# A change to a kernel

A Trainium2 kernel in raw Bass. Each change is traced through the code before it is run; then its result is given, and at the end why.

## The inputs

From the reference program:

~~~python
D_MODEL = 1024
BATCH = 1
SEQ = 256
DEPTH = 1
CTX_LEN = 256
GRID_W = 64
A_CHUNK = 2 * GRID_W
A_WIDTH = D_MODEL
A_GROUPS = 8
A_GROUP_DIM = A_WIDTH // A_GROUPS
GLA_HEADS = 4
GLA_DK = D_MODEL // 2
GLA_DV = D_MODEL
GLA_HEAD_K = GLA_DK // GLA_HEADS
GLA_HEAD_V = GLA_DV // GLA_HEADS
GLA_GATE_RANK = 16
GLA_TAU = 16.0
GLA_CHUNK = 64
N_EXPERTS = 16
N_EXPERT_GROUPS = 4
EXPERTS_PER_GROUP = N_EXPERTS // N_EXPERT_GROUPS
TOP_K = 2
D_EXPERT = 3 * D_MODEL // 2
MOE_BLOCK = 128
EPS = 1e-6
IN_SIZES = (2 * A_WIDTH, GLA_DK, GLA_DK, GLA_DV, GLA_DV, GLA_GATE_RANK, GLA_GATE_RANK, 2 * D_MODEL)
IN_COLS = sum(IN_SIZES)
DEPTH_2 = 2
CHUNK = 64
DN_HEADS = 8
DN_DK = 128
DN_DV = 128
DN_WIDTH = DN_HEADS * DN_DK
CONV_K = 4
SA_HEADS = 8
SA_HD = 128
SA_WIDTH = SA_HEADS * SA_HD
IDX_HEADS = 8
IDX_HD = 64
TOPK_MAX = 256
Q_BLOCK = 128
XA_HEADS = 4
XA_HD = 256
XA_WIDTH = XA_HEADS * XA_HD
N_MEM = 256
ROPE_THETA = 500000.0
ROPE_DIV = 4
N_BRANCH = 3
NORM_EPS = 1e-6
def setup_inputs(seed=0):
    out = dict(first_inputs(seed))
    for name, value in second_inputs(seed + 1).items():
        if name != "x":
            out[name + "_2"] = value
    return out
def setup_inputs(seed=0):
    import zlib
    import numpy as np
    out = dict(_drawn_inputs(seed))
    spreads = {}
    factors = {'g_norm1': 2.859,
     'b_gate2': 3.742,
     'gla_norm_g': 5.618,
     'sgu_ln_g': 8.0,
     'sgu_ln_b': 5.76,
     'sgu_b': 6.18,
     'b_branch': 8.0,
     'norm_mem_2': 8.0,
     'dn_norm_2': 13.623,
     'norm_final_2': 8.02,
     'g_norm2': 3.353,
     'b_router': 2.779,
     'norm_ffn_2': 5.645}
    for name, (base, spread) in spreads.items():
        noise = np.random.default_rng([zlib.crc32(name.encode()), seed]).standard_normal(out[name].shape)
        drawn = base * np.exp(spread * noise) if base else spread * noise
        out[name] = __import__('jax').numpy.asarray(drawn.astype(out[name].dtype))
    for name, factor in factors.items():
        out[name] = (out[name] * factor).astype(out[name].dtype)
    return out
~~~

## The kernel

This version passes the check below. Parts that the changes do not touch are left out, as marked.

~~~python
import numpy as np
import concourse.bass as bass
from concourse import mybir
from contextlib import ExitStack
F32 = mybir.dt.float32
F32R = mybir.dt.float32r
I32 = mybir.dt.int32
AF = mybir.ActivationFunctionType
OP = mybir.AluOpType
AX = mybir.AxisListType
ACT_SETS = [{AF.Exp, AF.Tanh}, {AF.Tanh, AF.Sigmoid}, {AF.Tanh, AF.Silu, AF.Sin}, {AF.Tanh, AF.Gelu_apprx_tanh}, {AF.Ln}, {AF.Sqrt}]
ANY_SET = {AF.Copy, AF.Identity, AF.Square, AF.Abs, AF.Relu}
T = 256
KT = 8
# ... lines 15 to 24 left out
def constants():
    p, f = np.meshgrid(np.arange(128), np.arange(128), indexing="ij")
    m = {"one": p >= 0, "eye": p == f, "le": p <= f, "ge": p >= f, "lt": p < f, "gt": p > f}
    small = np.zeros((128, 128), np.float32)
# ... lines 29 to 37 left out
        self.sem, self.count, self.used, self.at = sem, count, False, 0
def flat(waits):
    for w in waits:
        if isinstance(w, Tok):
            yield w
        elif w is not None:
            yield from flat(w)
def latest(waits):
    return max((w.at for w in flat([waits])), default=0)
class Stream:
    def __init__(self, sem):
        self.sem, self.q, self.at = sem, [], 0
    def do(self, fn, *waits, tok=None, ns=100):
        t, ws = tok or Tok(), list(flat(waits))
# ... lines 52 to 54 left out
        t.at = self.at = max(self.at, latest(ws) + 60) + ns
# ... lines 56 to 59 left out
        for _, _, t in self.q:
# ... lines 61 to 75 left out
        self.t, self.free = t, []
class Part:
    def __init__(self, hi, lo):
        self.hi, self.lo, self.tok = hi, lo, {}
# ... lines 80 to 85 left out
class Lane:
    def __init__(self, *parts):
        self.parts, self.pending = list(parts), None
    def step(self):
        while self.parts:
            self.pending = next(self.parts[0], "end")
            if self.pending != "end":
                return
            self.parts.pop(0)
    def due(self):
        if callable(self.pending):
            return 0 if self.pending() else None
        return latest(self.pending)
class Program:
    NB = 6
    SLOT = 4096
    def __init__(self, nc, A, ctx):
        self.nc, self.A, self.ctx = nc, A, ctx
# ... lines 104 to 106 left out
        ctx.enter_context(nc.sbuf_tensor("arena", [128, 53200], F32))
        self.banks = [Bank(ctx.enter_context(nc.psum_tensor(f"bank{i}", [128, 512], F32))) for i in range(8)]
# ... lines 109 to 111 left out
        self.small = self.at("small", 3584, [512])
# ... lines 113 to 117 left out
        self.ONE, self.EYE = self.mask["one"], self.mask["eye"]
        self.sm = self.cst[:, 128 * len(MASKS):128 * len(MASKS) + 128]
        self.EPS = self.sm[:, 0:1]
# ... lines 121 to 123 left out
        self.lanes = []
    def sem(self, n):
        return self.ctx.enter_context(self.nc.semaphore(n))
    def at(self, name, off, shape, dt=F32):
        return self.nc.alloc_sbuf_tensor_at(name, [128] + shape, dt, offset=BASE + 4 * off)
    def col(self, n, i=0, k=1):
        return self.pf[:, COL[n] + i:COL[n] + i + k]
    def mm(self, out, l, r, start, stop, *w):
        k = 1 if l.dtype == F32R else 4
        return self.pe.do(lambda e: e.matmul(out, l, r, start=start, stop=stop, skip_group_check=True), *w,
                          ns=max(k * r.free_size(), (k + 1) // 2 * l.free_size()) / 2.4)
# ... lines 135 to 137 left out
    def af(self, out, i, func, *w, bias=0.0, scale=1.0, accum=None):
        ns = 93 * (1 + (not isinstance(scale, float)) + (not isinstance(bias, float))) + 0.83 * i.free_size()
        if func not in ANY_SET:
            if not any(func in s for s in self.sets):
                self.sets, ns = [s for s in ACT_SETS if func in s], ns + 1283
            self.sets = [s for s in self.sets if func in s]
        return self.act.do(lambda e: e.activation(out, i, func, bias=bias, scale=scale, accum_out=accum), *w, ns=ns)
    def acp(self, out, i, *w):
        return self.act.do(lambda e: e.copy(out, i), *w, ns=80 + 0.83 * i.free_size())
    def tt(self, out, a, b, op, *w, on=None):
        s = on or self.dve
        return s.do(lambda e: e.tensor_tensor(out, a, b, op), *w, ns=70 + 1.04 * out.free_size() * (1 if s is self.dve else 2))
    def ts(self, out, a, s1, s2, o1, o2, *w, on=None):
        s = on or self.dve
        if s2 is None:
            return s.do(lambda e: e.tensor_scalar(out, a, s1, None, o1), *w, ns=130 + 0.8 * out.free_size())
        return s.do(lambda e: e.tensor_scalar(out, a, s1, s2, o1, o2), *w, ns=130 + 0.8 * out.free_size())
    def stt(self, out, a, s, b, o1, o2, *w, rev1=False):
        return self.dve.do(lambda e: e.scalar_tensor_tensor(
            out=out, in0=a, scalar=s, in1=b, op0=o1, op1=o2, reverse1=rev1), *w, ns=130 + 1.04 * out.free_size())
    def cp(self, out, i, *w, on=None):
        return (on or self.dve).do(lambda e: e.tensor_copy(out, i), *w, ns=70 + 0.52 * out.free_size())
    def rcp(self, out, i, *w):
        return self.dve.do(lambda e: e.reciprocal(out, i), *w, ns=70 + 6.3 * out.free_size())
# ... lines 162 to 167 left out
    def dma(self, q, out, src, sem, count, *w):
        t = q.do(lambda e: e.dma_start(out, src).then_inc(sem, 16), *w, tok=Tok(sem, count), ns=60)
        t.at = self.bus = max(self.bus, t.at + 1500) + out.free_size() * out.shape[0] * 4 / 360
        return t
    def load(self, out, src, *w, q=None):
        self.nload += 1
        return self.dma(q or self.sp, out, src, self.sem(f"load{self.nload}"), 16, *w)
    def add_slot(self, i, off, *free):
        s = Slot(self.at(f"slot{i}", off, [self.SLOT]), self.at(f"slot{i}r", off, [self.SLOT], F32R), self.sem(f"ring{i}"), i)
        self.idle.append((s, list(flat(free))))
        self.pump()
    def pump(self):
        while self.want_ and self.idle:
# ... lines 181 to 186 left out
            for view, src in parts:
                s.n += 16
                t = self.dma(self.sp, view(s.t), src, s.sem, s.n, free)
# ... lines 190 to 193 left out
    def release(self, key, *read):
        s, _ = self.held.pop(key)
# ... lines 196 to 212 left out
        part.tok[k] = [th, tl]
    def bank(self):
# ... lines 215 to 218 left out
    def call(self, fn):
        self.todo.append(("call", fn))
# ... lines 221 to 225 left out
    def step(self):
        for t in self.todo:
# ... lines 228 to 233 left out
            s, ld = self.held[t[1]]
# ... lines 235 to 239 left out
        elif t[0] == "plain":
            s, ld = self.held[t[1]]
# ... lines 242 to 247 left out
    def unit(self, key, c0, n, xs, tm, evac, last, view=None):
        st = {}
        def part(h):
            def f(q):
# ... lines 252 to 254 left out
                for j, (xp, bk) in enumerate(zip(xs, st["b"])):
                    first = h == 0
                    for g in range(2 if tm else n // 128):
                        gs = slice(128 * g, 128 * g + 128)
                        for k in range(4):
                            kk = 4 * h + k
                            for w, v, wt in ((q.hi, xp.hi, q.th), (q.hi, xp.lo, q.th), (q.lo, xp.hi, q.tl)):
# ... lines 262 to 264 left out
                                first = False
# ... lines 266 to 275 left out
    def units(self, key, w, c0, xs, tm, evac):
        self.mixed((key, w, c0, xs, tm, evac))
    def mixed(self, *loads, load=True):
        for key, w, c0, *_ in loads if load else ():
            self.want(key, [self.block(w, c0)])
        for u in range(2):
            for key, w, c0, xs, tm, evac in loads:
                self.unit(key, 256 * u, 256, xs, tm, lambda xp, b, c, t, c0=c0, evac=evac: evac(xp, b, c0 + c, t), u == 1)
    def side_step(self, now=None):
        self.lanes = [l for l in self.lanes if l.parts]
# ... lines 286 to 289 left out
    def run(self, ratio=1):
        while self.todo:
            self.step()
            for _ in range(ratio):
                self.side_step(self.pe.at)
    @staticmethod
    def need(done, *keys):
        ready = lambda: all(k in done for k in keys)
        if not ready():
            yield ready
# ... lines 300 to 318 left out
def bc(a, n, axis):
    a = a.unsqueeze(axis)
    s = list(a.shape)
    s[axis] = n
    return a.to_broadcast(s)
def phase_a(P):
    A, Z = P.A, P.Z
    mm, tp, af, acp, tt, ts, stt, cp, rcp, fill = P.mm, P.tp, P.af, P.acp, P.tt, P.ts, P.stt, P.cp, P.rcp, P.fill
    col, sm, ONE, EYE, EPS, x = P.col, P.sm, P.ONE, P.EYE, P.EPS, P.x
    LE, GE = P.mask["le"], P.mask["ge"]
    B = P.banks
# ... lines 330 to 336 left out
    hx = Part(hx_hi, new("hx_lo", [KT, T], F32R)[0])
    hc_hi, HC = new("hc_hi", [KT, T], F32R)
    hc = Part(hc_hi, new("hc_lo", [KT, T], F32R)[0])
    ctx, CX = new("ctx", [KT, T])
    kx, QK = new("kx", [4, T])
    qx = new("qx", [4, T])[0]
    vx = new("vx", [2, 1024])[0]
    kc, KC = new("kc", [4, T])
    vc, VC = new("vc", [2, 1024])
    la, LA = new("la", [2, 4, T])
# ... lines 347 to 352 left out
    sguw, SGUW = new("sguw", [8, 128])
    sgub = new("sgub", [8, 128])[0]
    lr, LR = new("lr", [2, T])
    cs, _ = new("cs", [KT, 32])
    md0, MD = new("md0", [16, 32])
    md1, md2 = P.at("md1", MD, [16, 32]), None
    lnr = P.at("lnr", HC, [2, 1024])
    gt_tmp = HC + 2048
    gates = P.at("gates", HC, [16, T])
    bb = P.at("bb", CX, [2, 4, T])
# ... lines 363 to 366 left out
    ob = Part(P.at("ob_hi", LA, [KT, T], F32R), P.at("ob_lo", VC, [KT, T], F32R))
    m = P.at("m", LC, [KT, T])
    mp = Part(P.at("m_hi", QK, [KT, T], F32R), P.at("m_lo", LC, [KT, T], F32R))
    mod = P.small[:, 0:64]
    sqx = P.at("sqx", UU, [KT, T])
    sqc = P.at("sqc", ZV, [KT, T])
# ... lines 373 to 379 stand in the diff
    stage1 = [P.at(f"stage1{i}", WLR + 512 * i, [512]) for i in range(2)]
    l_pf = P.load(P.pf[:], A["cols"])
    l_cst = P.load(P.cst[:], A["cst"])
    l_mem = P.load(mem[:], A["memT"])
    w_mod = lambda g, i: [(lambda t: t[:, 0:4096].rearrange("p (k n) -> p k n", k=2),
                           A["w_mod"][256 * i:256 * i + 256, 2048 * g:2048 * g + 2048].rearrange("(k p) n -> p k n", p=128))]
    kv = lambda l, i: (("kv", l, i), A["w_mem_kv"][l], 512 * i, [(mem0, mem1)[l]], i >= 2, ev_kv(l))
    kv_load = lambda i, zone: P.want(("kv", 0, i), [P.block(A["w_mem_kv"][0], 512 * i)], zone)
    kv_load(0, 3)
    kv_load(1, 3)
    for i in range(3):
# ... lines 391 to 396 stand in the diff
    P.want(("mod", 0, 1), w_mod(0, 1), 30)
    f_lr = fill(wlr[:], 0.0, on=P.pool)
    f_g2 = fill(wg2[0:64, :], 0.0, on=P.pool)
# ... lines 400 to 406 stand in the diff
    c0 = af(cs[:, :, 0], col("c", 0, 8), AF.Silu, l_pf, f_cs)
    c1 = af(cs[:, :, 1], col("c_ctx", 0, 8), AF.Silu, l_pf, f_cs)
    bank_mod = B[3]
    def mod_part(g, i):
        def f(s, ld):
            t = None
            w = s[:, 0:4096].rearrange("p (k t j n) -> p k t j n", k=2, t=16, j=4)
            for k in range(2):
                for j in range(4):
                    t = mm(bank_mod.t[32 * j:32 * j + 32, :].rearrange("p (t n) -> p t n", t=16),
                           cs[:, 2 * i + k, :], w[:, k, :, j, :], i == 0 and k == 0, i == 3 and k == 1,
                           ld, c1, c0, bank_mod.free if i == 0 else None)
            mods[g] = t
            return t
        return f
    mods, modcol = {}, {}
    def mod_done(g, md, *w):
        t = P.dve.do(lambda e: e.transpose(md[:].rearrange("p t n -> p (t n)"), bank_mod.t[:, :]), mods[g], *w)
        bank_mod.free = [t]
        return t
    def rstd(src, sq, out, bank, ld):
        t = af(sq[:], src, AF.Square, ld)
        for k in range(KT):
            t2 = mm(bank.t[:, 0:T], ONE, sq[:, k, :], k == 0, k == KT - 1, t, l_cst, bank.free)
        t = af(out, bank.t[:, 0:T], AF.Sqrt, t2, bias=EPS, scale=1.0 / 1024)
        bank.free = [t]
        return rcp(out, out, t)
    def staggered(part, src, scaled, *w):
        th = {}
        for k in range(KT + 1):
            if k < KT:
                t = scaled(k)
                th[k] = [t, acp(part.hi[:, k, :], src[:, k, :], t, *w)]
            if k:
# ... lines 441 to 446 stand in the diff
    def ev_kv(l):
        def f(xp, b, c, t):
            n, j = nst[0] // 2 + 1, c // 256
# ... lines 450 to 495 stand in the diff
        j = (c - 2560) // 128
        done["k", xp is hx, j // 2] = r = acp(pa((kx if xp is hx else kc)[:, j:j + 2, :]), b[:], t, done["start"])
        return r
    def ev_v(xp, b, c, t):
        c -= 3072
        done["v", xp is hx, c // 256] = r = cp((vx if xp is hx else vc)[:, :, c:c + 256],
                                              b[:].rearrange("p (a n) -> p a n", a=2), t, done["start"])
        return r
    def ev_q(xp, b, c, t):
        j = (c - 2048) // 128
        done["q", j // 2] = r = af(pa(qx[:, j:j + 2, :]), b[:], AF.Copy, t, done["start"], scale=128 ** -0.5)
# ... lines 507 to 511 left out
    def ev_u(xp, b, c, t):
        done["u", c // 256] = r = af(pa(u[:, c // 128:c // 128 + 2, :]), b[:], AF.Gelu_apprx_tanh, t, done["gla"])
        return r
    def ev_r(xp, b, c, t):
        j = (c - 4096) // 128
        done["r", j // 2] = r = af(pa(rr[:, j:j + 2, :]), b[:], AF.Silu, t, done["gla"])
        return r
    def ev_g(xp, b, c, t):
        j = (c - 5152) // 128
        for a in range(2):
            r = af(gates[:, j + a, :], b[:, 256 * a:256 * a + 256], AF.Sigmoid, t, done["ln"], done["gla"],
                   bias=col("b_branch", j + a))
        done["g", j // 2] = r
        return r
    need = lambda *ks: P.need(done, *ks)
    def lr_part(q):
        t = None
        for r, (xp, bk) in enumerate(((hx, P.bank()), (hc, P.bank()))):
            for k in range(KT):
# ... lines 531 to 537 stand in the diff
    gl = P.at("gl", UU, [8, T])
    S16 = 1.0 / 16
    def decays(r, dst, w):
        for d in range(2):
            tmp = gtmp[:, d]
            ta, tn = [], []
            for g in range(2):
                bk = B[4 + 2 * d + g]
                for a in range(2):
                    h = 2 * g + a
                    t = mm(bk.t[:, 256 * a:256 * a + 256], wg2[32 * d:32 * d + 32, 128 * h:128 * h + 128],
                           lr[32 * d:32 * d + 32, r, :], a == 0, a == 1, done["lr", r], l_g2, bk.free if a == 0 else None)
                for a in range(2):
                    h = 2 * g + a
                    src = bk.t[:, 256 * a:256 * a + 256]
                    ta.append(af(tmp[:, h, :], src, AF.Abs, t, w, bias=col("b_gate2", 4 * d + h)))
                for a in range(2):
                    h = 2 * g + a
                    src = bk.t[:, 256 * a:256 * a + 256]
                    tn.append(ts(dst[:, d, h, :], src, col("b_gate2", 4 * d + h), 0.0, OP.add, OP.min, ta[-1], w))
                bk.free = [tn[-1]]
            t = af(tmp, tmp, AF.Exp, ta, scale=-1.0)
            t = af(tmp, tmp, AF.Ln, t, bias=ONE[:, 0:1])
            done["la", r, d] = tt(dst[:, d], dst[:, d], tmp, OP.subtract, t, tn)
            yield done["la", r, d]
            w = [w, done["la", r, d]]
    def ctx_state(d, h, i):
        e, kt = gl[:, 2 * i, :], gl[:, 2 * i + 1, :].rearrange("p (a n) -> p a n", a=2)
        L = lc[:, d, h, :]
        w = done["la", 1, d]
        t = P.dve.do(lambda s: s.tensor_tensor_scan(e, L, L, 0.0, OP.add, OP.bypass), w, gfree[i])
        if d == 0:
            t = ts(P.small[:, 64 + i:65 + i], e[:, T - 1:T], S16, None, OP.mult, None, t, gfree[i])
            t = af(e, e, AF.Exp, t, bias=P.small[:, 64 + i:65 + i], scale=-S16)
        else:
            t = tt(e, e, L, OP.subtract, t)
            t = af(e, e, AF.Exp, t, scale=S16)
        t = tt(e, e, kc[:, h, :], OP.mult, t, done["k", False, h // 2])
        bk = B[4 + i % 4]
        yield t, bk.free
        for a in range(2):
            t2 = tp(bk.t[:, 128 * a:128 * a + 128], e[:, 128 * a:128 * a + 128], t, bk.free, l_cst)
        t = acp(kt, bk.t[:, 0:256].rearrange("p (a n) -> p a n", a=2), t2, gfree[i])
        yield t
        for a in range(2):
            t2 = mm(bk.t[:, 256:512], kt[:, a, :], vc[:, a, 256 * h:256 * h + 256], a == 0, a == 1, t, bk.free,
                    done["v", False, h])
# ... lines 585 to 596 stand in the diff
        tq, tk, ti, tst = [], [], [], []
        for d in range(2):
            for c in range(2):
                b = bb[:, d, h, 128 * c:128 * c + 128]
                cc = slice(128 * c, 128 * c + 128)
                nm, pm = (sc_mid[i][:, d, h, c:c + 1] for i in range(2))
                tq.append(af(qm[d][:, cc], b, AF.Exp, done["bb"], fr, bias=nm, scale=S16))
                tk.append(af(km[d][:, cc], b, AF.Exp, done["bb"], fr, bias=pm, scale=-S16))
            ti.append(af(qi[d], bb[:, d, h, :], AF.Exp, done["bb"], fr, scale=S16))
            tst.append(af(kst[d], bb[:, d, h, 128 * d:128 * d + 128], AF.Exp, done["bb"], fr,
                          bias=sc_tot[:, d, h, d:d + 1], scale=-S16))
        wk, wq = done["k", True, h // 2], done["q", h // 2]
        mq, mk, mi, ms = [], [], [], []
        for d in range(2):
# ... lines 611 to 613 left out
            mi.append(tt(qi[d], qi[d], q, OP.mult, ti, wq))
        b4, b5, b6, b7 = B[4], B[5], B[6], B[7]
        yield mq, mk, ms, b4.free, b5.free
        for d in range(2):
            for c in range(2):
                cc = slice(128 * c, 128 * c + 128)
                t = mm(b4.t[:, 256 * d + 128 * c:256 * d + 128 * c + 128], km[d][:, cc], qm[d][:, cc], d == 0 and c == 0,
                       d == 1 and c == 1, mq[d], mk[d], b4.free)
# ... lines 622 to 627 stand in the diff
        b4.free = [t1, t3]
# ... lines 629 to 657 stand in the diff
            t_s = af(sq[j], b7.t[:, 256 * j:256 * j + 256], AF.Square, t)
        b7.free = [t_s]
        yield t_s
        for j in range(2):
            t = mm(b4.t[:, 0:T], ONE, sq[j], j == 0, j == 1, t_s, b4.free)
        rs = qi[0]
        t = af(rs, b4.t[:, 0:T], AF.Sqrt, t, bias=EPS, scale=1.0 / 256)
        b4.free = [t]
        t = rcp(rs, rs, t)
# ... lines 667 to 673 stand in the diff
    def gla():
        yield from need(("lr", 1), ("lr", 0))
        yield from decays(1, lc, [done["start"], hc.tok[KT - 1]])
        yield from decays(0, la, [done["start"], hc.tok[KT - 1]])
        done["decay"] = [done["la", r, d] for r in range(2) for d in range(2)]
        t = None
        tb = []
        for d in range(2):
            for h in range(4):
                for c in range(2):
# ... lines 684 to 690 stand in the diff
                        t = stt(bb[:, d, h, cc], bb[:, d, h, cc], P.small[:, 192 + 2 * h + c:193 + 2 * h + c], L,
                                OP.subtract, OP.subtract, t, rev1=True)
                    tb.append(t)
        yield tb
        b5 = bb[:].rearrange("p d h (c n) -> p d h c n", c=2)
        for d in range(2):
            mid, end = (63, 127) if d == 0 else (64, 0)
            ts(sc_mid[0][:, d], b5[:, d, :, :, mid], -S16, None, OP.mult, None, tb)
            ts(sc_mid[1][:, d], b5[:, d, :, :, mid], S16, None, OP.mult, None, tb)
# ... lines 700 to 721 stand in the diff
                P.split_x(ob, 2 * h + j, o[:, h, j, :], t, done["gla"])
            yield
    def sgu_side():
        yield from need("lnr", *[("zv", i) for i in range(4)])
        yield l_lnr
        st = P.small[:, 208:232].rearrange("p (a b s) -> p a b s", a=2, b=2)
        mv = P.small[:, 232:236].rearrange("p (a s) -> p a s", a=2)
        wz = [done["zv", i] for i in range(4)]
        t1 = []
        for a in range(2):
            t = [P.dve.do(lambda e, a=a, b=b: e.bn_stats(st[:, a, b, :], zv[:, a, 512 * b:512 * b + 512]), wz)
                 for b in range(2)]
            t = P.dve.do(lambda e, a=a: e.bn_aggr(mv[:, a, :], st[:, a].rearrange("p b s -> p (b s)")), t)
            t1.append(t)
        t = af(mv[:, :, 1], mv[:, :, 1], AF.Sqrt, t1, bias=EPS)
        t = rcp(mv[:, :, 1], mv[:, :, 1], t)
        tz = []
        for a in range(2):
            t2 = ts(zv[:, a, :], zv[:, a, :], mv[:, a, 0:1], mv[:, a, 1:2], OP.subtract, OP.mult, t)
            t2 = tt(zv[:, a, :], zv[:, a, :], lnr[:, 0, :], OP.mult, t2, l_lnr)
            tz.append(tt(zv[:, a, :], zv[:, a, :], lnr[:, 1, :], OP.add, t2, l_lnr))
        done["ln"] = tz
        yield from need("gla", *[("u", i) for i in range(4)])
        yield tz, [done["u", i] for i in range(4)]
        tb = []
        for i in range(4):
            bk = B[4 + i]
            for g in range(2):
                for n in range(2):
                    gg = 2 * i + g
                    t = mm(bk.t[:, 256 * g + 128 * n:256 * g + 128 * n + 128], zv[:, n, 128 * gg:128 * gg + 128],
                           sguw[:, gg, :], g == 0 and n == 0, g == 1 and n == 1, tz, l_sgu, bk.free)
            tb.append(t)
        yield tb
        for i in range(4):
            bk = B[4 + i]
            d4 = mix[:, i].rearrange("p (g n t) -> p g n t", g=2, n=2)
            t = tt(d4, bk.t[:].rearrange("p (g n t) -> p g n t", g=2, n=2), bc(sgub[:, 2 * i:2 * i + 2, :], 2, 2),
                   OP.add, tb[i], l_sgu, done["gla"])
            bk.free = [t]
            t = tt(pa(u[:, 2 * i:2 * i + 2, :]), pa(u[:, 2 * i:2 * i + 2, :]), mix[:, i], OP.mult, t, done["u", i])
            for g in range(2):
                P.split_x(sgu, 2 * i + g, u[:, 2 * i + g, :], t, tb)
# ... lines 765 to 780 stand in the diff
    P.plain("mem", mem_again)
    def late_loads():
# ... lines 783 to 790 stand in the diff
    P.modcol = modcol
    gt1 = P.small[:, 32:40]
# ... lines 793 to 799 stand in the diff
        t = mod_done(2, md0, modcol["gt1"], modcol["sh2"])
        t2 = tt(sc2[:, 0], md0[:, 0:8, 0], col("b_mod", 32, 8), OP.add, t)
        modcol["sc2"] = stt(sc2[:, 0], sc2[:, 0], 1.0, col("g_norm2", 0, 8), OP.add, OP.mult, t2)
        modcol["gt2"] = tt(gt2, md0[:, 8:16, 0], col("b_mod", 40, 8), OP.add, t)
    P.until(done, "decay")
    for i in range(2):
        P.units(f"zv{i}", w_in, 1024 + 512 * i, [hx], True, ev_zv)
        mod_load(1, i)
    for i in range(4):
# ... lines 809 to 814 stand in the diff
    P.call(mod1)
    for i in range(2):
        P.units(f"r{i}", w_in, 4096 + 512 * i, [hx], False, ev_r)
        mod_load(2, i)
    P.until(done, "ln")
    for i in range(4):
        P.units(f"g{i}", w_in, 5152 + 512 * i, [hx], False, ev_g)
        if i < 2:
            mod_load(2, 2 + i)
    P.call(mod2)
# ... lines 825 to 828 left out
    def lc_free():
        return [done["gla"]] + [sgu.tok[k] for k in range(KT)]
    def ev_b(xp, b, c, t):
# ... lines 832 to 834 left out
        t = tt(pa(m[:, j:j + 2, :]), pa(m[:, j:j + 2, :]), gb, OP.add, r, done["m", j])
        for a in range(2):
            P.split_x(mp, j + a, m[:, j + a, :], t, done["gla"])
        done["mp"] = t
        return r
    def ev_o(xp, b, c, t):
# ... lines 841 to 847 stand in the diff
    P.call(P.drain)
    for i in range(2):
        P.units(f"wa{i}", A["w_a"], 512 * i, [sgu], False, ev_a)
    for i in range(2):
        P.units(f"wb{i}", A["w_b"], 512 * i, [ob], False, ev_b)
    for i in range(2):
        P.units(f"wo{i}", A["w_o"], 512 * i, [mp], False, ev_o)
    P.gt2, P.sc2, P.modcol, P.doneA, P.doneB = gt2, sc2, modcol, done, {}
def phase_b(P):
    A, Z = P.A, P.Z
    mm, tp, af, acp, tt, ts, stt, cp, rcp, red = P.mm, P.tp, P.af, P.acp, P.tt, P.ts, P.stt, P.cp, P.rcp, P.red
    col, sm, ONE, EPS, x, B = P.col, P.sm, P.ONE, P.EPS, P.x, P.banks
    LT = P.mask["lt"]
    pa = lambda a: a.rearrange("p a t -> p (a t)")
    P.m_free = [P.x_tok[k] for k in range(KT)]
    P.modcol = list(P.modcol.values())
# ... lines 864 to 873 left out
    rs = P.at("rs", Z + 25088, [T])
# ... lines 875 to 877 left out
    P.mkv = P.at("mkv", Z + Layout2.MK, [4096])
    P.mk = P.mkv[:, 0:2048].rearrange("p (k t) -> p k t", k=KT)
    P.mv = P.mkv[:, 2048:4096].rearrange("p (a n) -> p a n", a=2)
    sq = P.at("sq", Z + 16384, [KT, T])
    br = P.small[:, 236:237]
    done = P.doneB
# ... lines 884 to 911 left out
    def route():
# ... lines 913 to 917 left out
        B[4].free = [t]
# ... lines 919 to 935 left out
        L = B[5].t[:, 0:32].rearrange("p (a b) -> p a b", a=2)
        t = red(m_[0], L, OP.max, t2)
        t = tt(prob, L, b16(m_[0]), OP.subtract, t)
        B[5].free = [t]
# ... lines 940 to 984 left out
        t2 = stt(posm, pb[:, 0:32].rearrange("p (a b) -> p a b", a=2), 1.0, am, OP.add, OP.mult, t)
        t = cp(cnt, pb[:, 32:48], t)
        B[5].free = [t]
# ... lines 988 to 1034 left out
        bk = B[3 + part]
# ... lines 1036 to 1039 left out
        bk.free = [r]
# ... lines 1041 to 1058 left out
        bk = B[6]
# ... lines 1060 to 1063 left out
        bk.free = [done["selT", e]]
# ... lines 1065 to 1067 left out
        B[5].free = [t]
# ... lines 1069 to 1091 left out
        P.call(lambda e=e: hidden(e, 0))
# ... lines 1093 to 1101 left out
        P.call(lambda e=e: combine(e))
# ... lines 1103 to 1105 left out
        P.kv_tok = P.load(P.mkv[:], A["kv"][:, 0, :], P.kv_done, done["down", 15], q=P.pool)
# ... lines 1107 to 1140 left out
    def more():
# ... lines 1142 to 1173 left out
        for n, w, j, bk, o, st in (("g", "w_eg", 0, 0, 0, True), ("g", "w_eg", 1, 0, 256, False), ("u", "w_eu", 0, 1, 0, True),
                                   ("u", "w_eu", 1, 1, 256, False), ("g", "w_eg", 2, 2, 0, True), ("u", "w_eu", 2, 2, 256, False)):
            w3 = W[:].rearrange("p (k n) -> p k n", k=8)
            ld = weights(lambda ex, w=w, j=j: A[w][bass.ds(ex, 1), :, 512 * j:512 * j + 512].rearrange(
# ... lines 1178 to 1182 left out
        for part, (g_, u_) in enumerate(((B[0].t[:], B[1].t[:]), (B[2].t[:, 0:256], B[2].t[:, 256:512]))):
# ... lines 1184 to 1191 left out
        for j in range(3):
            w3 = W[:].rearrange("p (k n) -> p k n", k=4)
            ld = weights(lambda ex, j=j: A["w_ed"][bass.ds(ex, 1), 512 * j:512 * j + 512, :].rearrange(
# ... lines 1195 to 1213 left out
        before = list(flat([done["comb", 15], [done["y", g] for g in range(4)], done["selT", 15]]))
# ... lines 1215 to 1228 left out
        B[4].free = [t]
# ... lines 1230 to 1235 left out
N_CC = 128 * len(C_MASKS) + 32
# ... lines 1237 to 1262 left out
class Layout2:
    KQ, V = (4096, 10240), (6144, 12288)
    CC, ROPE = 8192, 9152
    D, G, U, TT = 13312, 14848, 17920, 18944
    ODN, XQ = 19968, 22016
    IQ, SMT, IK, SCORE, RELU = 24064, 25088, 25344, 25600, 25984
# ... lines 1269 to 1271 left out
def small_weights(P, l, *w):
    A, Z = P.A, P.Z
# ... lines 1274 to 1279 left out
def prepare_c(P, *w):
    A, Z, L = P.A, P.Z, Layout2
    tt, ts, stt, cp, af = P.tt, P.ts, P.stt, P.cp, P.af
    cc = P.cc = P.at("cc", Z + L.CC, [N_CC])
    rope = P.rope = P.at("rope", Z + L.ROPE, [4, T])
    P.cm = {n: cc[:, 128 * i:128 * i + 128] for i, n in enumerate(C_MASKS)}
    o = 128 * len(C_MASKS)
    cs = P.ccol = {n: cc[:, o + i:o + i + 1] for i, n in enumerate(C_SMALL)}
    P.e16 = cc[:, o + 16:o + 32]
    P.l_cc = l_cc = P.load(cc[:], A["cstc"], *w, q=P.pool)
    posi = P.nc.alloc_sbuf_tensor_at("posi", [128, T], I32, offset=BASE + 4 * (Z + L.TURNS))
    l_pos = P.load(posi[:], A["positions"].partition_broadcast(128), *w, q=P.pool)
    P.wsm = [small_weights(P, 0, *w), None]
    P.hb = P.small[:, 376:424]
    P.hb_tok = ts(P.hb, P.col("b_gate_2", 0, 48), 0.5, None, OP.mult, None)
# ... lines 1295 to 1312 left out
        P.rope_tok = [t]
    P.lanes.append(Lane(tables()))
def phase_c(P, out):
    A, Z, L = P.A, P.Z, Layout2
    mm, tp, af, acp, tt, ts, stt, cp, rcp, red = P.mm, P.tp, P.af, P.acp, P.tt, P.ts, P.stt, P.cp, P.rcp, P.red
    col, sm, ONE, EYE, EPS, x, B = P.col, P.sm, P.ONE, P.EYE, P.EPS, P.x, P.banks
    LE, cm, l_cc, rope, hb = P.mask["le"], P.cm, P.l_cc, P.rope, P.hb
    pa = lambda a: a.rearrange("p a t -> p (a t)")
    at = lambda n, o, s, dt=F32: P.at(n, Z + o, s, dt)
# ... lines 1322 to 1345 left out
    rs = at("rs_", L.RELU, [T])
# ... lines 1347 to 1356 left out
        P.pe_read[i] = [P.pe_read[i], P.doneB["down", 15]]
    SW16 = list(range(16, 32)) + list(range(16))
    SW8 = list(range(8, 16)) + list(range(8)) + list(range(16, 32))
    def rotate(a, n, ci, tmp, mask_, *w):
        p = a.shape[0]
        cos, sin = (bc(rope[0:p, 2 * ci + j, :], n, 1) for j in range(2))
        t0 = P.dve.do(lambda e: e.stream_shuffle(tmp, a, mask_), *w)
        t1 = tt(tmp, tmp, sin, OP.mult, t0, P.rope_tok)
        t2 = tt(a, a, cos, OP.mult, t0, P.rope_tok)
# ... lines 1366 to 1375 left out
        B[7].free = [t]
# ... lines 1377 to 1382 left out
    def layer(l):
        done = {}
        w_in = A["w_in_2"][l]
        need = lambda *ks: P.need(done, *ks)
# ... lines 1387 to 1494 left out
        def delta(g):
# ... lines 1496 to 1631 left out
            X, Y_, W = bank
# ... lines 1633 to 1819 left out
        def wb(br, i, part, first=False, last=False):
# ... lines 1821 to 1830 left out
        P.lanes = [Lane(strengths(), delta(0), delta(1)),
                   Lane(index(), memory(0), memory(2), chosen(0), chosen(2), chosen(4), chosen(6)),
                   Lane(memory(1), memory(3), best(), chosen(1), chosen(3), chosen(5), chosen(7))]
# ... lines 1834 to 1849 left out
        P.mixed(dq(1), wb(2, 0, XA, first=True))
# ... lines 1851 to 1938 left out
    P.alog_free, P.maskb_free, P.sm_free = [], [], []
# ... lines 1940 to 1949 left out
def build(nc, A, out, stop=None):
    with ExitStack() as ctx:
        A = dict(A, kv=nc.dram_tensor("kv", (128, 2, 4096), F32, kind="Internal").ap())
        P = Program(nc, A, ctx)
# ... lines 1954 to 1998 left out
~~~

## The check

Each version is built for the chip and then run in the instruction-level simulator with its race detector on. The run must end, and the outputs must be finite and agree with the reference within bounds. A version can fail by a data race, a semaphore race, a deadlock, NaN or inf, wrong values, a read of memory that it has not written, or a refusal by the build. The simulator fills memory that was never written with NaN and refuses most reads of bytes that still belong to an earlier tile. The race detector takes semaphore waits and drains, with what follows from them, as order. Queue order serves between TensorE's matmuls and transposes, except in the row-tile case below; on another engine it does not order a compute instruction's write after an earlier compute instruction's read, whatever the distance. It also counts as data races, when nothing orders them, two engines on one PSUM bank and 32-partition quadrant, reads included; two matmuls from different row tiles of one tiling mode into one bank and quadrant; and two Pool instructions in which different Q7 cores both read or both write the same 16 partitions, the cores being counted from each operand's start partition. A wait on an engine's compute instruction covers its earlier compute instructions. Most reads of SBUF or PSUM bytes last written under another tensor's name are refused, padding included.

## Change 1, to the kernel above

~~~diff
--- before.py
+++ after.py
@@ -373,7 +373,7 @@
     rsx = P.at("rsx", LR, [T])
     rsc = P.at("rsc", LR + T, [T])
     mem, memsq = P.at("mem", HX + 2048, [KT, T]), P.at("memsq", HX, [KT, T])
-    rsm = P.small[:, 256:512]
+    rsm, rsmt = P.small[:, 256:512], P.small[:, 238:240]
     mem0 = Part(P.at("mem0_hi", KC, [KT, T], F32R), P.at("mem0_lo", SGUW, [KT, T], F32R))
     stage0 = [P.at(f"stage0{i}", KC + 2048 + 512 * i, [512]) for i in range(2)]
     mem1 = Part(P.at("mem1_hi", HC, [KT, T], F32R), P.at("mem1_lo", HC + 2048, [KT, T], F32R))
@@ -391,6 +391,7 @@
         P.add_slot(i, P.R0 + P.SLOT * i)
     P.add_slot(20, LA)
     P.add_slot(21, QK)
+    P.add_slot(22, HC)
     l_x = P.load(x[:], A["xT"])
     P.want(("mod", 0, 0), w_mod(0, 0))
     kv_load(2, 30)
@@ -400,7 +401,7 @@
     f_cs = fill(cs[:], 0.0, on=P.pool)
     l_lr = [P.load(wlr[:, :, 32 * d:32 * d + 16], A["w_lr"][:, :, 16 * d:16 * d + 16], f_lr) for d in range(2)]
     l_g2 = [P.load(wg2[32 * d:32 * d + 16, :], A["w_gate2"][d], f_g2) for d in range(2)]
-    kv_load(3, 3)
+    kv_load(3, 30)
     P.want(("mod", 0, 2), w_mod(0, 2))
     P.want(("mod", 0, 3), w_mod(0, 3))
     l_ctx = P.load(ctx[:], A["ctxT"])
@@ -441,6 +442,16 @@
                 t, h = th[k - 1]
                 part.tok[k - 1] = [h, tt(part.lo[:, k - 1, :], src[:, k - 1, :], part.hi[:, k - 1, :].bitcast(F32), OP.subtract,
                                          t, h, *w)]
+    sqm = af(memsq[:], mem[:], AF.Square, l_mem)
+    bk = B[5]
+    for k in range(KT):
+        t = mm(bk.t[:, 0:T], ONE, memsq[:, k, :], k == 0, False, sqm, l_cst)
+    for a in range(2):
+        for k in range(KT):
+            t = mm(bk.t[:, T + a:T + a + 1], memsq[:, k, 128 * a:128 * a + 128], ONE[:, 0:1], False, k == KT - 1)
+    t = [af(rsm, bk.t[:, 0:T], AF.Sqrt, t, bias=EPS, scale=1.0 / 1024), af(rsmt, bk.t[:, T:T + 2], AF.Sqrt, t, bias=EPS, scale=1.0 / 1024)]
+    bk.free = t[1:]
+    t_rm = [rcp(rsm, rsm, t), rcp(rsmt, rsmt, t)]
     done, nst = {}, [0]
     P.stage = [P.sem("stage0"), P.sem("stage1")]
     P.kv_done = [None, None]
@@ -450,46 +461,61 @@
             s = nst[0] % 2
             nst[0] += 1
             st = (stage0, stage1)[l][s]
-            r = acp(st[:], b[:], t, P.kv_done[s], done["lr", 1] if l else None)
+            w = [t, t_rm, P.kv_done[s], done["lr", 1] if l else None]
             if j < 4:
+                r = tt(st[:].rearrange("p (a n) -> p a n", a=2), b[:].rearrange("p (a n) -> p a n", a=2), bc(rsm, 2, 1), OP.mult, w)
                 dst, src = A["kv"][:, l, 512 * j:512 * j + 512], st[:]
             else:
+                for a in range(2):
+                    r = af(st[:, 256 * a:256 * a + 256], b[:, 256 * a:256 * a + 256], AF.Copy, w, scale=rsmt[:, a:a + 1])
                 dst = A["kv"][:, l, 2048:4096].rearrange("p (a n) -> p a n", a=2)[:, :, 256 * (j - 4):256 * (j - 4) + 256]
                 src = st[:].rearrange("p (a n) -> p a n", a=2)
             P.kv_done[s] = P.dma(P.pool, dst, src, P.stage[s], 16 * n, r)
             return r
         return f
-    t_rm = rstd(mem[:], memsq, rsm, B[5], l_mem)
-    staggered(mem0, mem, lambda k: stt(mem[:, k, :], mem[:, k, :], col("norm_mem_2", k), rsm, OP.mult, OP.mult, t_rm))
+    staggered(mem0, mem, lambda k: ts(mem[:, k, :], mem[:, k, :], col("norm_mem_2", k), None, OP.mult, None, sqm, l_pf))
     memtok = list(flat(mem0.tok.values()))
-    for i in range(2):
-        P.mixed(kv(0, i), load=False)
+    P.mixed(kv(0, 0), load=False)
     norms = {}
     nx = P.at("nx", UU, [KT, T])
     ncx = P.at("ncx", ZV, [KT, T])
     def norm_in(r):
         src, sq, rs, n, bank, ld = ((x, sqx, rsx, nx, B[4], l_x), (ctx, sqc, rsc, ncx, B[5], l_ctx))[r]
-        t = rstd(src[:], sq, rs[:], bank, ld)
+        t = af(sq[:], src[:], AF.Square, ld)
+        yield
+        for k in range(KT):
+            t2 = mm(bank.t[:, 0:T], ONE, sq[:, k, :], k == 0, k == KT - 1, t, l_cst, bank.free)
+        t = af(rs[:], bank.t[:, 0:T], AF.Sqrt, t2, bias=EPS, scale=1.0 / 1024)
+        bank.free = [t]
+        t = rcp(rs[:], rs[:], t)
         norms[r] = tt(n[:], src[:], bc(rs[:], KT, 1), OP.mult, t)
-    P.call(lambda: norm_in(0))
+        yield
+    nin = [norm_in(0), norm_in(1)]
+    sc = mod.rearrange("p (a k r) -> p a k r", a=4, k=8)[:, 0:2]
+    def mod0():
+        done["start"] = [mods[0], P.kv_done]
+        t = mod_done(0, md0)
+        t1 = tt(sc[:, 1], md0[:, 0:8, 0:2], bc(col("b_mod", 0, 8), 2, 2), OP.add, t)
+        t0 = tt(sc[:, 0], md0[:, 8:16, 0:2], bc(col("b_mod", 8, 8), 2, 2), OP.add, t)
+        t0 = stt(sc[:, 0], sc[:, 0], 1.0, bc(col("g_norm1", 0, 8), 2, 2), OP.add, OP.mult, t0)
+        modcol["1"] = [t0, t1]
+    def h_in(r):
+        src, part = ((nx, hx), (ncx, hc))[r]
+        staggered(part, src, lambda k: ts(src[:, k, :], src[:, k, :], sc[:, 0, k, r:r + 1], sc[:, 1, k, r:r + 1],
+                                      OP.mult, OP.add, norms[r], modcol["1"]), memtok, done["start"])
+    P.call(lambda: next(nin[0]))
+    P.mixed(kv(0, 1), load=False)
+    P.call(lambda: next(nin[0]))
     P.plain(("mod", 0, 0), mod_part(0, 0))
     P.mixed(kv(0, 2), load=False)
     P.plain(("mod", 0, 1), mod_part(0, 1))
+    P.call(lambda: next(nin[1]))
     P.mixed(kv(0, 3), load=False)
     P.plain(("mod", 0, 2), mod_part(0, 2))
-    P.call(lambda: norm_in(1))
+    P.call(lambda: next(nin[1]))
     P.plain(("mod", 0, 3), mod_part(0, 3))
-    P.run(0)
-    t_nx, t_nc = norms[0], norms[1]
-    done["start"] = [mods[0], P.kv_done]
-    t = mod_done(0, md0)
-    sc = mod.rearrange("p (a k r) -> p a k r", a=4, k=8)[:, 0:2]
-    t1 = tt(sc[:, 1], md0[:, 0:8, 0:2], bc(col("b_mod", 0, 8), 2, 2), OP.add, t)
-    t0 = tt(sc[:, 0], md0[:, 8:16, 0:2], bc(col("b_mod", 8, 8), 2, 2), OP.add, t)
-    t0 = stt(sc[:, 0], sc[:, 0], 1.0, bc(col("g_norm1", 0, 8), 2, 2), OP.add, OP.mult, t0)
-    for r, (src, part) in enumerate(((nx, hx), (ncx, hc))):
-        staggered(part, src, lambda k, r=r, src=src: ts(src[:, k, :], src[:, k, :], sc[:, 0, k, r:r + 1], sc[:, 1, k, r:r + 1],
-                                                    OP.mult, OP.add, norms[r], t0, t1), memtok)
+    P.call(mod0)
+    P.call(lambda: h_in(0))
     w_in = A["w_in"]
     pa = lambda a: a.rearrange("p a t -> p (a t)")
     def ev_k(xp, b, c, t):
@@ -531,7 +557,7 @@
                 for w, v, wt in ((q.hi, xp.hi, q.th), (q.hi, xp.lo, q.th), (q.lo, xp.hi, q.tl)):
                     t = mm(bk.t[:, 0:T], w[:, k, :], v[:, k, :], k == 0 and w is q.hi and v is xp.hi,
                            k == KT - 1 and w is q.lo, wt, xp.tok[k], bk.free)
-            done["lr", r] = acp(lr[0:64, r, :], bk.t[0:64, 0:T], t, t_nx, t_nc)
+            done["lr", r] = acp(lr[0:64, r, :], bk.t[0:64, 0:T], t, norms.values())
             bk.free = [done["lr", r]]
         return t
     gtmp = P.at("gtmp", ZV, [2, 4, T])
@@ -585,12 +611,13 @@
         done["s", d, h] = cp(L, bk.t[:, 256:512], t2)
         bk.free = [done["s", d, h]]
         gfree[i] = [done["s", d, h]]
-    gfree = [[t_h for t_h in hx.tok[KT - 1]] for _ in range(4)]
-    tm_ = {}
+    gfree = [[] for _ in range(4)]
+    gl2 = P.at("gl2", SGUW, [8, T])
+    gls, xfree = [gl, gl2], [[], []]
     def x_head(h):
+        gl, tm_, fr = (gls[h % 2], {}, xfree[h % 2])
         q, k = qx[:, h, :], kx[:, h, :]
         c2 = lambda a: a.rearrange("p (c n) -> p c n", c=2)
-        fr = gfree[0]
         qm, km, qi = ([gl[:, 3 * d + i, :] for d in range(2)] for i in range(3))
         kst = [gl[:, 6, 128 * d:128 * d + 128] for d in range(2)]
         att = gl[:, 7, :]
@@ -622,6 +649,7 @@
         for d in range(2):
             t2 = tp(b5.t[:, 128 * d:128 * d + 128], kst[d], ms[d], b5.free)
         t_kt = acp(gl[:, 6, :], b5.t[:, 0:256], t2)
+        b5.free = [t_kt]
         t1 = tt(c2(att), b4.t[:, 0:256].rearrange("p (c n) -> p c n", c=2), bc(LE, 2, 1), OP.mult, t, fr)
         t3 = tt(c2(km[0]), b4.t[:, 256:512].rearrange("p (c n) -> p c n", c=2), bc(GE, 2, 1), OP.mult, t)
         t_att = tt(att, att, km[0], OP.add, t1, t3)
@@ -629,29 +657,22 @@
         yield t_kt, t_att, mi
         for d in range(2):
             t = mm(b5.t[:, 256:512] if d == 0 else b6.t[:, 0:256], kst[d], vx[:, d, 256 * h:256 * h + 256], True, True,
-                   t_kt, b6.free, done["v", True, h])
+                   t_kt, (b5, b6)[d].free, done["v", True, h])
             S1 = km[1] if d == 0 else qm[1]
             t = stt(S1, lc[:, d, h, :], sc_dec[:, d, h, d:d + 1], b5.t[:, 256:512] if d == 0 else b6.t[:, 0:256],
                     OP.mult, OP.add, t, done["s", d, h], t1, t3)
             (b5 if d == 0 else b6).free = [t, t_kt]
             tm_[d] = t
-        first = True
+        yield tm_[0], tm_[1], b7.free
         for j in range(2):
             js = slice(128 * j, 128 * j + 128)
             for c in range(2):
                 cc = slice(128 * c, 128 * c + 128)
                 out = b7.t[:, 256 * j + 128 * c:256 * j + 128 * c + 128]
-                mm(out, vx[:, c, 256 * h + 128 * j:256 * h + 128 * j + 128], att[:, cc], first, False, t_att, b7.free)
-                first = False
+                mm(out, vx[:, c, 256 * h + 128 * j:256 * h + 128 * j + 128], att[:, cc], j == 0 and c == 0, False, t_att, b7.free)
                 mm(out, lc[:, c, h, js], qi[c][:, cc], False, False, mi[c], done["s", c, h])
-        yield tm_[0], tm_[1]
-        for j in range(2):
-            js = slice(128 * j, 128 * j + 128)
-            for c in range(2):
-                cc = slice(128 * c, 128 * c + 128)
                 S1 = km[1] if c == 1 else qm[1]
-                t = mm(b7.t[:, 256 * j + 128 * c:256 * j + 128 * c + 128], S1[:, js], qi[1 - c][:, cc], False,
-                       j == 1 and c == 1, tm_[0], tm_[1])
+                t = mm(out, S1[:, js], qi[1 - c][:, cc], False, j == 1 and c == 1, mi[1 - c], tm_[0], tm_[1])
         t_o = acp(pa(o[:, h]), b7.t[:], t, done["ctx"])
         sq = [km[0], qm[0]]
         for j in range(2):
@@ -667,7 +688,7 @@
         for j in range(2):
             t = stt(o[:, h, j, :], o[:, h, j, :], col("gla_norm_g", 2 * h + j), rs, OP.mult, OP.mult, t, t_o)
         done["o", h] = t
-        gfree[0] = [t]
+        xfree[h % 2] = [t]
     sc_mid = [P.small[:, 128 + 16 * i:144 + 16 * i].rearrange("p (d h c) -> p d h c", d=2, h=4) for i in range(2)]
     sc_tot = P.small[:, 160:176].rearrange("p (d h c) -> p d h c", d=2, h=4)
     sc_dec = P.small[:, 176:192].rearrange("p (d h c) -> p d h c", d=2, h=4)
@@ -684,7 +705,7 @@
                     cc = slice(128 * c, 128 * c + 128)
                     L = la[:, d, h, cc]
                     t = P.dve.do(lambda s, a=bb[:, d, h, cc], L=L: s.tensor_tensor_scan(a, L, L, 0.0, OP.add, OP.bypass),
-                                 done["la", 0, d], t_nc)
+                                 done["la", 0, d])
                     if d == 1:
                         t = ts(P.small[:, 192 + 2 * h + c:193 + 2 * h + c], bb[:, d, h, 128 * c + 127:128 * c + 128], 1.0,
                                None, OP.mult, None, t)
@@ -700,22 +721,28 @@
             t = ts(sc_tot[:, d], b5[:, d, :, :, end], S16, None, OP.mult, None, tb)
         done["bb"] = af(sc_dec[:], sc_tot[:], AF.Exp, t)
         yield
-        for h in range(4):
+    def heads(r):
+        yield from need("bb")
+        for h in (r, r + 2):
             yield from need(("k", False, h // 2), ("v", False, h))
             gs = [ctx_state(d, h, 2 * (h % 2) + d) for d in range(2)]
             while gs:
                 w = [next(g, "end") for g in gs]
-                gs = [g for g, r in zip(gs, w) if r != "end"]
+                gs = [g for g, t in zip(gs, w) if t != "end"]
                 if gs:
                     yield w
-        done["ctx"] = [done["s", d, h] for d in range(2) for h in range(4)]
-        gfree[0] = list(flat(gfree))
-        for h in range(4):
+        done["ctx", r] = [done["s", d, h] for d in range(2) for h in (r, r + 2)]
+        yield from need(("ctx", 1 - r))
+        done["ctx"] = [done["ctx", 0], done["ctx", 1]]
+        if r == 0:
+            xfree[0] = [done["ctx"], gfree]
+        for h in (r, r + 2):
             yield from need(("k", True, h // 2), ("q", h // 2), ("v", True, h))
             yield from x_head(h)
-            yield
+        done["gla", r] = [done["o", r], done["o", r + 2]]
+        yield from need(("gla", 1 - r))
         done["gla"] = [done["o", h] for h in range(4)]
-        for h in range(4):
+        for h in (r, r + 2):
             yield from need(("r", h))
             t = tt(pa(o[:, h]), pa(o[:, h]), pa(rr[:, 2 * h:2 * h + 2, :]), OP.mult, done["r", h], done["o", h])
             for j in range(2):
@@ -765,16 +792,17 @@
             done["sgu"] = t
             yield
     mix = P.at("mix", LC, [4, 512])
-    P.lanes = [Lane(gla()), Lane(sgu_side())]
+    P.lanes = [Lane(gla()), Lane(heads(0)), Lane(heads(1)), Lane(sgu_side())]
+    P.units("q", w_in, 2048, [hx], False, ev_q)
+    P.call(lambda: h_in(1))
     P.source("lr", wlr[:], wlr_lo[:], l_lr, 8, lr_part)
     P.units("k", w_in, 2560, [hx, hc], False, ev_k)
     for i in range(2):
         P.units(f"v{i}", w_in, 3072 + 512 * i, [hx, hc], True, ev_v)
-    P.units("q", w_in, 2048, [hx], False, ev_q)
     l_lnr, l_sgu = [], []
     def mem_again(s, ld):
         m3 = s[:, 0:2048].rearrange("p (k t) -> p k t", k=KT)
-        staggered(mem1, m3, lambda k: stt(m3[:, k, :], m3[:, k, :], col("norm_mem_2", 8 + k), rsm, OP.mult, OP.mult, ld),
+        staggered(mem1, m3, lambda k: ts(m3[:, k, :], m3[:, k, :], col("norm_mem_2", 8 + k), None, OP.mult, None, ld),
                   done["v", False, 3])
         return mem1.tok.values()
     P.want("mem", [(lambda t: t[:, 0:2048].rearrange("p (k t) -> p k t", k=KT), A["memT"])])
@@ -783,8 +811,10 @@
         w = [P.pe.last]
         for i, n in enumerate(("sgu_ln_g", "sgu_ln_b")):
             l_lnr.append(P.load(lnr[:, i, :], A[n].partition_broadcast(128), w, q=P.pool))
-        l_sgu.extend([P.load(sguw[:], A["sgu_wT"], q=P.pool), P.load(sgub[:], A["sgu_b"].partition_broadcast(128), q=P.pool)])
         done["lnr"] = l_lnr
+    def sgu_loads():
+        l_sgu.extend([P.load(sguw[:], A["sgu_wT"], done["gla"], q=P.pool),
+                      P.load(sgub[:], A["sgu_b"].partition_broadcast(128), done["gla"], q=P.pool)])
     def mod_load(g, i):
         P.want(("mod", g, i), w_mod(g, i))
         P.plain(("mod", g, i), mod_part(g, i))
@@ -793,7 +823,7 @@
     gt2 = P.small[:, 56:64]
     sc2 = P.small[:, 40:56].rearrange("p (a k) -> p a k", a=2)
     def mod1():
-        t = mod_done(1, md0, t0, t1)
+        t = mod_done(1, md0, modcol["1"])
         modcol["gt1"] = tt(gt1, md0[:, 0:8, 0], col("b_mod", 16, 8), OP.add, t)
         modcol["sh2"] = tt(sc2[:, 1], md0[:, 8:16, 0], col("b_mod", 24, 8), OP.add, t)
     def mod2():
@@ -809,6 +839,7 @@
         P.mixed(kv(1, i))
     P.call(late_loads)
     P.until(done, "gla")
+    P.call(sgu_loads)
     for i in range(2):
         P.units(f"u{i}", w_in, 512 * i, [hx], False, ev_u)
         mod_load(1, 2 + i)
@@ -841,7 +872,7 @@
         j = c // 128
         for a in range(2):
             r = stt(x[:, j + a, :], b[:, 256 * a:256 * a + 256], gt1[:, j + a:j + a + 1], x[:, j + a, :], OP.mult, OP.add, t,
-                    modcol["gt1"], t_nx)
+                    modcol["gt1"], norms[0])
             P.x_tok[j + a] = r
         return r
     P.x_tok = {}
~~~

### Trace

**Step 1. Hunks in order.**
- `rsmt = P.small[:, 238:240]` joins `rsm` (256:512).
- Slot 22 is added at HC, and `kv_load(3, 30)` changes zone.
- A new block makes row and column reciprocal norms of mem in B[5]. `ev_kv` now scales at evacuation, K on DVE and V on ACT. mem0 is scaled by the gain only.
- `norm_in` becomes a generator. `mod0` and `h_in` become queued calls, and `P.run(0)` goes.
- The `lr` acp waits `norms.values()`.
- `gfree` starts empty. `gl2` sits at SGUW, `xfree` is new, and `x_head` is regrouped.
- The scan drops `t_nc`.
- `gla` is split into `gla` and `heads(0)`, `heads(1)`. Unit q moves first, and the sgu loads move after `gla`.

**Step 2. The B[5] block.** `mm(bk.t[:, 0:T], ONE, memsq[:, k, :], k == 0, False, ...)` starts the bank at k=0. The Trainium skill (PSUM) says that `first_mm` clears the bits of the whole 2 KiB bank. Column 256 (a=0, k=0, start False) then finds its bit clear and overwrites, and k=1..7 add. Column 257 does the same for a=1. No second start clears the open sums. `memsq[:, k, 128a:128a+128]` as stationary, against one column of ONE, gives token 128a+p on partition p, so `rsmt[:, a]` is per token. Both Sqrt reads use the old `t`, since the list is built before assignment. `bk.free = t[1:]` is the later ACT read and covers the first. EPS and ONE are ordered by `l_cst` on the first matmul.

**Step 3. Does late scaling reach the right axis?** For i=0,1, j is 0..3 and the bank is features by two blocks of 256 tokens. `bc(rsm, 2, 1)` varies along tokens, and all partitions hold the same sum. For i=2,3, j is 4..7 and the bank holds token block a at 256a, scaled by `rsmt[:, a:a+1]`. One PSUM input goes to `tensor_tensor`, and the Copy takes a [128,1] scale, which the skill's ScalarE page allows. Stage slot s is guarded by `P.kv_done[s]`, and `w` holds `t_rm`. Each path returns its last write, so the DMA and the bank release wait for both ACT copies. mem_again drops `rsm` too, and layer 1 goes through the same `ev_kv`, so the scale is applied once.

**Step 4. mem scaled in place.** ACT reads mem for the square while DVE may write it. `ts(mem..., sqm, l_pf)` waits on `sqm`, so that closes.

**Step 5. Slot 22 over hc.** Zone selection is in lines left out. The slot spans HC to HC+4096, where hc, mem1 and later lnr live. Its one candidate user is `kv_load(3, 30)`. hc is written by `staggered(..., memtok, done["start"])`, with `done["start"] = [mods[0], P.kv_done]`. `mods[0]` is the PE's last mod matmul, after `kv(0, 3)`, and a PE wait covers its earlier work, as do the stage DMAs. The splits that read the slot precede those matmuls. No later zone-30 want is printed.

**Step 6. Removed `P.run(0)`: is any token now read too early?** `done["start"]`, `modcol["1"]` and `norms` are read inside calls or evacuators. The queue runs first square, kv 1, norm 0, mod 0, kv 2, mod 1, second square, kv 3, mod 2, norm 1, mod 3, `mod0`, `h_in(0)`, q, `h_in(1)`, lr, k, v. Each generator is advanced exactly twice and has two yields. The eager `hx.tok[KT - 1]` in `gfree` was replaced, and `mod1` reads `modcol["1"]`. q needs only hx. The lanes exist from the start, but `need` holds gla on lr, heads on bb and sgu on lnr.

**Step 7. Emptied `gfree`.** gl at UU overlays nx. The scan writes `e` after `done["la", 1, d]`, which descends from the lr matmul for hc. That matmul follows, on the PE, the hx matmuls that waited `xp.tok[k]`, so nx's ACT and DVE reads are done. bb over ctx without `t_nc`: `done["la", 0, d]` descends from the lr acp, which waits `norms.values()`. rsx and rsc under lr are covered by the same wait. gtmp over ncx waits `hc.tok[KT-1]`.

**Step 8. ctx_state in two lanes.** Lane 0 uses i=0,1, gl rows 0..3 and B[4], B[5]. Lane 1 uses i=2,3, rows 4..7 and B[6], B[7]. Heads 2 and 3 wait `gfree[i]`. These are disjoint.

**Step 9. Two x_heads share B[4]..B[7].** Could a bank stay open across a yield while the other lane writes it?
- Second segment: b4 and b5 are filled, read, and released by `b5.free = [t_kt]` and `b4.free = [t1, t3]` before the yield.
- Third: b5's upper half and b6 are written after `(b5, b6)[d].free` and released by the stt.
- Fourth: all b7 matmuls, which formerly straddled a yield, now run together with one start at j=0, c=0, and end at `b7.free = [t_s]`.
- Fifth: b4 is taken and freed.

No bank is held over a yield, so interleaving only reorders whole uses. The added `mi[1 - c]` orders the cross qi operand.

**Step 10. Scratch of the heads.** Head 0 uses gl, and `xfree[0] = [done["ctx"], gfree]` waits for both lanes' states. Heads 2 and 3 wait on the last stt of heads 0 and 1, which follows every PE, ACT and DVE use. `tm_` is now local. Head 1 starts with empty `fr` on gl2, over mem0_lo. Its first writes wait `done["bb"]`, which descends from lr matmuls issued after all mem0 matmuls. gl2 takes 8·256 = 2048 words, the size mem0_lo already had there. Every gl2 row is written before it is read.

**Step 11. sgu loads.** sguw and sgub overwrite gl2, and both DMAs wait `done["gla"]`, the final DVE writes of all four heads. The sgu matmuls need `u`, whose units are queued after `P.call(sgu_loads)`, so `l_sgu` is filled when read.

**Step 12. Meeting of the lanes.** `done["ctx", r]` and `done["gla", r]` are each set before the other side's `need`, so neither lane blocks the other for good. Tokens waited on have always been emitted, so no cycle appears. ob writes follow `done["gla"]`. Where `o` lies is not printed. Its first write still waits `done["ctx"]` of both lanes, and earlier heads were already written there while later inputs lived.

**Step 13. rsm and rsmt live longer.** Layer 1's evacuations now read them. Printed phase-A users of small stop at 236, and `P.hb` (376:424) belongs to `prepare_c`, whose call site is left out. The evacuations feed bank waits on the PE, which later DVE work waits on.

**Step 14. Weighing.** No printed line yields a fault. The riskiest new access is lane 1's ACT write into gl2 over mem0_lo with an empty free list. `done["bb"]`, through the lr matmuls, closes it. The interleaved banks are closed by the releases before each yield. What remains lies in lines left out: zone choice, the place of `o`, and later users of small. The forecast is a pass.

Verdict before the run: it passes the check (chance of passing: 77 in 100).

### Result

The version passed the check.

## Why change 1 passed

A near version failed with a data race:

~~~text
PsumBankConflict: PSUM bank conflict (core 0): PE WRITE(bank5) and the earlier Activation READ(bank5) both use PSUM bank 5, partitions 0-31, and nothing orders them: the earlier instruction is Activation instruction #174 and engine PE is only synchronized with Activation instructions through #173.
Prior Instruction I-19051 : ACT TensorCopy wait:S[done_pe]>=82 out=[dt.float32@gl_123_set+1536:[[2048, 128], [1, 256]]] in=[dt.float32@bank5_set:[[512, 128], [1, 256]]]  update:S[done_act]++1
[cut]
~~~

From that version to this one:

~~~diff
--- before.py
+++ after.py
@@ -650,4 +650,5 @@
             t2 = tp(b5.t[:, 128 * d:128 * d + 128], kst[d], ms[d], b5.free)
         t_kt = acp(gl[:, 6, :], b5.t[:, 0:256], t2)
+        b5.free = [t_kt]
         t1 = tt(c2(att), b4.t[:, 0:256].rearrange("p (c n) -> p c n", c=2), bc(LE, 2, 1), OP.mult, t, fr)
         t3 = tt(c2(km[0]), b4.t[:, 256:512].rearrange("p (c n) -> p c n", c=2), bc(GE, 2, 1), OP.mult, t)
@@ -657,5 +658,5 @@
         for d in range(2):
             t = mm(b5.t[:, 256:512] if d == 0 else b6.t[:, 0:256], kst[d], vx[:, d, 256 * h:256 * h + 256], True, True,
-                   t_kt, b6.free, done["v", True, h])
+                   t_kt, (b5, b6)[d].free, done["v", True, h])
             S1 = km[1] if d == 0 else qm[1]
             t = stt(S1, lc[:, d, h, :], sc_dec[:, d, h, d:d + 1], b5.t[:, 256:512] if d == 0 else b6.t[:, 0:256],
~~~

The weakest place is PSUM bank 5 once `heads(0)` and `heads(1)` run `x_head` in two lanes. Each head has ACT read the bank in `t_kt = acp(gl[:, 6, :], b5.t[:, 0:256], t2)` and later has PE write its upper half, while the other head may use the bank at the `yield t_kt, t_att, mi` between them.

Two lines keep it right. `b5.free = [t_kt]` publishes the ACT read before the yield, so the other lane's `tp(... b5.free)` waits for it. `(b5, b6)[d].free` makes the d == 0 matmul wait for whatever the other lane last left on bank 5, not only for its own `t_kt`.

The near version lacks both. Its message names a PE write to bank5 against an earlier ACT read, `gl_123_set+1536:[[2048, 128], [1, 256]]`: the 256-column copy into row 6 of gl, i.e. `t_kt`. PE had waited only through Activation #173, and the read is #174. Which PE instruction wrote is cut from the message; likely the other head's transpose or its d == 0 matmul.

With one lane, a head's own `t_kt` wait and the later `(b5 if d == 0 else b6).free = [t, t_kt]` were enough. The rule, one bank and 32-partition quadrant with two engines unordered, is in the message and in the skill's PSUM page, which gives `PSUM_COLLISION` on trn2.

The trace in hindsight. Step 9 decided it: it asked whether a bank stays open across a yield and quoted both lines that the near version lacks. Its "b4 and b5 are filled, read, and released" in the second segment is exactly what `b5.free = [t_kt]` supplies. Two statements were loose, and neither changes the verdict. Step 5 called `kv_load(3, 30)` the one candidate user of slot 22, although `kv_load(2, 30)` and the `("mod", 0, 1)` want carry zone 30 too; their matmuls also precede `mods[0]` on the PE. Step 6 left `kv(0, 0)`, which is queued first, out of its order. Step 5 rested on zone selection in left-out lines, step 12 on the unprinted place of `o`, and step 13 on the unprinted call site of `prepare_c`; the pass settles all three for the simulator's schedule, and the chip was not run.

To carry over. When a generator that shares PSUM banks is split into two interleaved lanes, check for every bank that the other lane can use at the next yield that its free list covers each read before that yield, and that the first write of each later use waits on that list and not just on its own lane's tokens.
